# A change to a kernel

A Trainium2 kernel in Tile. Each change is traced through the code before it is run; then its result is given, and at the end why.

## The inputs

From the reference program:

~~~python
D_MODEL = 1024
BATCH = 1
SEQ = 256
DEPTH = 2
MLA_HEADS = 8
MLA_NOPE = 64
MLA_ROPE = 32
MLA_QK = MLA_NOPE + MLA_ROPE
MLA_V = 64
MLA_Q_RANK = 384
MLA_KV_RANK = 256
ROPE_BASE = 10000.0
Q_BLOCK = 128
GLA_HEADS = 4
GLA_DK = 64
GLA_DV = 128
GLA_GATE_RANK = 16
GLA_TAU = 16.0
GLA_CHUNK = 64
S5_CH = 512
S5_GROUP = 16
S5_GROUPS = S5_CH // S5_GROUP
S5_STATE = 64
S5_DT_MIN = 0.001
S5_DT_MAX = 0.1
N_BRANCH = 3
BRANCH_W = 512
D_FF = 4 * D_MODEL
EPS = 1e-6
IN_SIZES = (MLA_Q_RANK, MLA_KV_RANK, MLA_ROPE,
            GLA_HEADS * GLA_DK, GLA_HEADS * GLA_DK, GLA_HEADS * GLA_DV, GLA_GATE_RANK, GLA_HEADS * GLA_DV,
            S5_CH,
            N_BRANCH * D_MODEL)
D_IN = sum(IN_SIZES)
DEPTH_2 = 1
HEAD_DIM = 64
HEADS_PER_GROUP = 8
DILATED_GROUPS = ((128, 1), (512, 4), (2048, 16))
N_GROUPS = len(DILATED_GROUPS)
N_ATTN_HEADS = N_GROUPS * HEADS_PER_GROUP
ATTN_W = N_ATTN_HEADS * HEAD_DIM
ATTN_OUT_W = HEADS_PER_GROUP * HEAD_DIM
BLOCK = 128
RMS_EPS = 1e-6
def setup_inputs(seed=0):
    out = dict(first_inputs(seed))
    for name, value in second_inputs(seed + 1).items():
        if name != "x":
            out[name + "_2"] = value
    return out
def setup_inputs(seed=0):
    import zlib
    import numpy as np
    out = dict(_drawn_inputs(seed))
    spreads = {}
    factors = {'mla_q_norm_g': 8.0,
     'mla_kv_norm_g': 8.0,
     'mla_q_head_g': 8.0,
     'mla_k_head_g': 8.0,
     'gla_b_gate': 2.752,
     'gla_out_g': 5.876,
     's5_lam_re': 64.0,
     's5_b_re': 3.423,
     's5_b_im': 3.375,
     's5_c_re': 3.444,
     's5_c_im': 3.448,
     's5_b_glu': 48.772,
     'gate_b': 8.0,
     'rel_bias_table_2': 8.005,
     'b_glu_2': 18.075,
     'b_dw_2': 9.731,
     'b_conv_ln_2': 18.719,
     'b_conv_out_2': 12.407,
     'g_post_ffn_2': 8.524,
     'g_pre_mix_2': 6.216,
     'g_conv_ln_2': 6.663,
     'g_post_mix_2': 7.252}
    for name, (base, spread) in spreads.items():
        noise = np.random.default_rng([zlib.crc32(name.encode()), seed]).standard_normal(out[name].shape)
        drawn = base * np.exp(spread * noise) if base else spread * noise
        out[name] = __import__('jax').numpy.asarray(drawn.astype(out[name].dtype))
    for name, factor in factors.items():
        out[name] = (out[name] * factor).astype(out[name].dtype)
    return out
~~~

## The kernel

This version passes the check below. Parts that the changes do not touch are left out, as marked.

~~~python
import math
from contextlib import ExitStack
import numpy as np
import concourse.bass as bass
import concourse.tile as tile
from concourse import mybir
from concourse._compat import with_exitstack
F32 = mybir.dt.float32
F32R = mybir.dt.float32r
U32 = mybir.dt.uint32
AF = mybir.ActivationFunctionType
OP = mybir.AluOpType
AX = mybir.AxisListType
P = 128
S = 256
D = 1024
EPS = 1e-6
NEG = -1e30
BIG = 3.0e38
PI = math.pi
# ... lines 21 to 24 left out
TWO_PI_LO = 2.0 * math.pi - 6.28125
GELU_C = math.sqrt(2.0 / math.pi)
# ... lines 27 to 34 left out
def _pp_cols():
    cols, n = {}, 0
    for l in range(2):
        for name, w in _PP1:
            cols[name, l] = (n, n + w)
            n += w
    for name, w in _PP2:
        cols[name] = (n, n + w)
        n += w
    return cols, n
PP_COLS, PP_N = _pp_cols()
_CST = [("ident", 128), ("ones", 128), ("cmask", 256), ("gmask", 128), ("reset", 256), ("iota", 64),
        ("cos", 32), ("sin", 32)]
CST_COLS = {}
# ... lines 49 to 53 left out
def f_blocks(w, l, c0, nk, n=1):
    return [(w, l, k, c0 + P * j, c0 + P * (j + 1)) for j in range(n) for k in range(nk)]
def t_blocks(w, l, ks, c0, c1):
    return [(w, l, k, c0, c1) for k in ks]
# ... lines 58 to 61 left out
    return out
def blk_w(b):
    return b[1] if b[0] is None else b[4] - b[3]
class Plan:
# ... lines 66 to 71 stand in the diff
        self.items.append((blocks, fn))
    def do(self, fn):
        self.items.append((None, fn))
    def step(self, gen, n=1, pri=0):
# ... lines 76 to 88 left out
    def units(self):
        return [b for b, _ in self.items if b is not None]
# ... lines 91 to 104 left out
def make(k, tc, ins, out, dbg=None):
    nc = tc.nc
    plan = Plan()
    k.nc, k.tc = nc, tc
    plan.tc = tc
    def split(H, L, src, scale=None):
        if scale is None:
            nc.scalar.activation(H, src, AF.Copy)
            nc.vector.tensor_sub(L, src, H)
        else:
            nc.scalar.activation(H, src, AF.Copy, scale=scale)
            nc.vector.scalar_tensor_tensor(L, src, scale, H.bitcast(F32), op0=OP.mult, op1=OP.subtract)
    def mm_f(ps, H, L, aH, aL, nk, off=0, m=P):
        for i in range(nk):
            w = slice((off + i) * m, (off + i + 1) * m)
            nc.tensor.matmul(ps, H[:, w], aH[:, i, :], start=(i == 0), stop=False)
            nc.tensor.matmul(ps, H[:, w], aL[:, i, :], start=False, stop=False)
            nc.tensor.matmul(ps, L[:, w], aH[:, i, :], start=False, stop=(i == nk - 1))
    def mm_t(ps, aH, aL, ki, t, H, L, cols, start, stop):
# ... lines 124 to 130 stand in the diff
        o = sm(n, f"rsq{n}") if out is None else out
        nc.gpsimd.tensor_tensor(o, m, k.mhalf[:, 0:1].to_broadcast([P, n]), op=OP.pow)
        return o
    def mm_tile():
        return k.ps_mm.tile([P, 512], F32, tag="mm", name="mm")
    def acc_tile():
        return k.ps_acc.tile([P, 512], F32, tag="acc", name="acc")
    def tr_tile():
        return k.ps_tr.tile([P, 512], F32, tag="tr", name="tr")
    def t4(name="t4", shape=(P, 1024), dt=F32):
        return k.main.tile(list(shape), dt, tag="t4", name=name)
    def t2(name="t2", shape=(P, 512), dt=F32):
        return k.main.tile(list(shape), dt, tag="t2", name=name)
    def t1(name="t1", shape=(P, 256), dt=F32):
        return k.main.tile(list(shape), dt, tag="t1", name=name)
    def behind(first, second):
        tc.add_manual_dep(second.ins, first.ins.name,
                          mybir.DependencyInfo(mybir.DependencyClass.Sync, mybir.DependencyReason.DATA))
    def dump(name, ap):
        if dbg is not None and name in dbg:
            nc.sync.dma_start(dbg[name], ap)
    def dump_x(name):
        if dbg is not None and name in dbg:
            for t in range(2):
                nc.sync.dma_start(dbg[name][:, t, :], k.xt[t])
    k.__dict__.update(split=split, mm_f=mm_f, mm_t=mm_t, sm=sm, rsq=rsq, mm_tile=mm_tile,
                      behind=behind, acc_tile=acc_tile, tr_tile=tr_tile, t4=t4, t2=t2, t1=t1, dump=dump, dump_x=dump_x)
    return plan
def norm_rs(k, ss, eps=EPS * D):
    m = k.sm(1, "nm")
    k.nc.vector.tensor_scalar(m, ss[:, 0:1], ss[:, 1:2], eps, op0=OP.add, op1=OP.add)
    return k.rsq(m, 1)
def transpose_half(k, t, q, src, g, dst):
    nc = k.nc
    ts = slice(t * P, (t + 1) * P)
    ps = {"m": k.mm_tile, "a": k.acc_tile, "t": k.tr_tile}[NT[2 * t + q]]()
    for j in range(4):
        c = q * 4 + j
        nc.tensor.transpose(ps[:, j * P:(j + 1) * P], src[:, c * P:(c + 1) * P], k.ident)
    H, L, i = dst(4 * q)
    if g is None:
        k.split(H[:, i:i + 4, ts], L[:, i:i + 4, ts], ps.rearrange("p (c n) -> p c n", c=4))
    else:
        for j in range(4):
            k.split(H[:, i + j, ts], L[:, i + j, ts], ps[:, j * P:(j + 1) * P], g[:, 4 * q + j:4 * q + j + 1])
def sumsq(k, src_half, ss, h):
    junk = k.nrm.tile([P, 512], F32, tag="junk", name="junk")
    k.nc.scalar.activation(junk, src_half, AF.Square, accum_out=ss[:, h:h + 1])
def raw_pair(k):
# ... lines 180 to 182 left out
def pair_of(h):
    return lambda c: (h[0], h[1], c)
def x_half(t, h, k):
    return k.xt[t][:, h * 512:(h + 1) * 512]
def residual_raw(k, t, accs, scale, g, dst):
    nc = k.nc
    with k.tc.high_priority(PRI_N):
        for h in range(2):
            xs = x_half(t, h, k)
            if scale is None:
# ... lines 193 to 195 left out
            transpose_half(k, t, h, k.xt[t], g, dst)
def token_ss(k, t):
    ss = k.sm(2, f"ss{t}")
    for h in range(2):
        sumsq(k, x_half(t, h, k), ss, h)
    return ss
def norm_full(k, t, rsn, ss, gb, dst):
    nc = k.nc
    rs = norm_rs(k, ss)
    nc.vector.tensor_scalar(rsn[:, t:t + 1], rs, math.sqrt(D), None, op0=OP.mult)
    xn = k.nrm.tile([P, D], F32, tag="xn", name="xn")
    nc.vector.scalar_tensor_tensor(xn, k.xt[t], rsn[:, t:t + 1], gb, op0=OP.mult, op1=OP.mult)
    for q in range(2):
        transpose_half(k, t, q, xn, None, dst)
def row_tile(k, i, name):
    gb = k.t4(name)
    k.nc.sync.dma_start(gb, k.ins["rows"][i:i + 1, :].partition_broadcast(P))
    return gb
def post_residual(k, t, accs, gb, eps=EPS * D):
    nc = k.nc
    ss = k.sm(2, "ssp")
# ... lines 217 to 220 left out
    sumsq(k, accs[0], ss, 0)
    scaled(0)
    sumsq(k, accs[1], ss, 1)
    rs = norm_rs(k, ss, eps)
    scaled(1)
    for h in range(2):
        xs = x_half(t, h, k)
        nc.vector.scalar_tensor_tensor(xs, ag[h], rs, xs, op0=OP.mult, op1=OP.add)
        yield h, slice(h * 512, (h + 1) * 512), xs
def spill_x(k, t):
    k.nc.sync.dma_start(k.xd[t], k.xt[t])
def full_norm(k, st, row, h):
    gb = row_tile(k, row, "gnorm")
    st.rsn = k.small.tile([P, 2], F32, tag="rsn", name="rsn")
    for t in range(2):
        norm_full(k, t, st.rsn, token_ss(k, t), gb, pair_of(h))
    st.hrs = k.small.tile([P, 2], F32, tag="hrs", name="hrs")
    k.nc.vector.tensor_scalar(st.hrs, st.rsn, 0.5, None, op0=OP.mult)
def load_x(k, src):
    k.xt = []
    for t in range(2):
        x = k.t4(f"x{t}")
        k.nc.sync.dma_start(x, src[t])
        k.xt.append(x)
def new_h(k):
    hH = k.act.tile([P, 8, S], F32R, tag="hH", name="hH")
    hL = k.act.tile([P, 8, S], F32R, tag="hL", name="hL")
    return hH, hL
def s5_setup(k, l, st):
    nc = k.nc
    pp = k.pp
# ... lines 252 to 255 left out
    def raw(name, i):
# ... lines 257 to 259 left out
    st.c, st.cs = raw("s5c", 2), raw("s5cs", 3)
    b, bs = raw("s5b", 0), raw("s5bs", 1)
# ... lines 262 to 272 left out
    st.f, st.r, st.ET, st.F = f, r, {}, {}
# ... lines 274 to 308 left out
    st.EL = sp.tile([P, 2, 4, 16, 2], F32, tag="EL", name="EL")
    for c in range(2):
        nc.scalar.activation(st.EL[:, 0, :, :, c], LR, AF.Copy)
        nc.scalar.activation(st.EL[:, 1, :, :, c], LI, AF.Copy, scale=(-1.0, 1.0)[c])
    for x, c in ((st.c, 1), (st.cs, 0)):
        xv = x.rearrange("p (j c) i -> p c j i", c=2)[:, c]
        nc.scalar.activation(xv, xv, AF.Copy, scale=-1.0)
    st.b, st.bs = b, bs
# ... lines 317 to 319 left out
    nc.vector.tensor_tensor(bu, bs, bcl(kb[:, 1], 16), op=OP.mult)
    nc.vector.tensor_add(b, bt, bu)
    for c in range(2):
        nc.scalar.activation(bs.rearrange("p (j c) i -> p c j i", c=2)[:, c],
                             b.rearrange("p (j c) i -> p c j i", c=2)[:, 1 - c], AF.Copy)
    yield
def s5_powers(k, st, name, nk, x, xs, ct, op):
    nc = k.nc
    js = slice(8 * ct, 8 * ct + 8)
    def lam(c):
        return bcl4(st.EL[:, c, 0:nk].rearrange("p k j c -> p (j c) k", c=2)[:, js], 16)
    o = k.t2(name, (P, 8, nk, 16))
    t = k.t2(name + "t", (P, 8, nk, 16))
    nc.vector.tensor_tensor(o, bck(x[:, js], nk), lam(0), op=OP.mult)
    nc.vector.tensor_tensor(t, bck(xs[:, js], nk), lam(1), op=OP.mult)
    nc.vector.tensor_tensor(o, o, t, op=op)
    return o
def s5_expand(k, dst, src):
    for g in range(2):
        rows, cols = slice(64 * g, 64 * g + 64), slice(16 * g, 16 * g + 16)
        k.nc.scalar.activation(dst[rows, :, :, cols], src[rows], AF.Copy)
def s5_tile_prep(k, st, ct):
    nc = k.nc
    js = slice(8 * ct, 8 * ct + 8)
    ep = k.s5ep
    s5_expand(k, ep[:, :, 0:1], st.b[:, js].unsqueeze(2))
    s5_expand(k, ep[:, :, 1:4], s5_powers(k, st, "s5e", 3, st.b, st.bs, ct, OP.add))
    epq = ep.rearrange("p (q c) s i -> p q c (s i)", c=2)
    for hq in range(2):
        ps = k.tr_tile()
        for qq in range(2):
            for c in range(2):
                nc.tensor.transpose(ps[:, (2 * qq + c) * P:(2 * qq + c + 1) * P], epq[:, 2 * hq + qq, c], k.ident)
        E = k.main.tile([P, 2, 2, P], F32, tag="gt", name="ET")
        nc.scalar.activation(E.rearrange("p a b c -> p (a b c)"), ps, AF.Copy)
        st.ET[2 * ct + hq] = E
    yield
    st.F[ct] = s5_powers(k, st, "s5f", 4, st.c, st.cs, ct, OP.subtract)
    s5_expand(k, k.s5F[:, :, 0:1], st.c[:, js].unsqueeze(2))
    s5_expand(k, k.s5F[:, :, 1:5], st.F[ct])
    Fq = k.s5F.rearrange("p (q c) s i -> p q c (s i)", c=2)
    ps = k.tr_tile()
    for c in range(2):
        for q in range(4):
            nc.tensor.matmul(ps[32 * q:32 * q + 32, 0:128], epq[:, q, c, 0:32], Fq[:, q, c, 0:128],
                             start=(c == 0), stop=(c == 1))
    for q in range(4):
        r32 = slice(32 * q, 32 * q + 32)
        nc.scalar.activation(k.W[r32, ct, :, r32], ps[r32, 0:128].rearrange("p (a b) -> p a b", a=4), AF.Copy)
    yield
def s5_tables(k, st):
    nc = k.nc
    def v(name):
# ... lines 373 to 394 left out
    st.Sn = k.t4("Sn", (P, 16, 64))
    nc.scalar.activation(st.Sn, rm, AF.Sin, scale=-TWO_PI_DN)
    nc.scalar.activation(ph, rm, AF.Sin, scale=PI)
    nc.scalar.activation(ph, ph, AF.Square)
    nc.scalar.activation(ph, ph, AF.Copy, scale=-2.0, bias=1.0)
    st.C = ph
    nc.vector.tensor_tensor(rm, bcm(k.reset[:, 0:64], 16), bcl(r4, 64), op=OP.mult)
    st.D = rm
    yield
def s5_tile_run(k, l, st, ct, prep):
    nc = k.nc
    js = slice(4 * ct, 4 * ct + 4)
    ps = k.tr_tile()
    for q in range(4):
        for kk in range(4):
            nc.tensor.matmul(ps[32 * kk:32 * kk + 32, 64 * q:64 * q + 64], k.ident[:, 32 * q:32 * q + 32],
                             st.su[:, ct, 3 - kk, :], start=True, stop=True)
    us = k.t1("s5us", (P, 4, 64))
    nc.scalar.activation(us.rearrange("p a b -> p (a b)"), ps[:, :S], AF.Copy)
    ps = k.acc_tile()
    for q in range(4):
        E = st.ET[2 * ct + q // 2][:, q % 2]
# ... lines 417 to 429 left out
    for c in range(2):
        nc.vector.tensor_tensor_scan(g[:, c], st.D[:, js].rearrange("p q n -> p (q n)"), a[:, c], 0.0,
# ... lines 432 to 440 left out
    F = st.F.pop(ct)
    if not prep:
        s5_expand(k, k.s5F[:, :, 1:5], F)
    ps = k.acc_tile()
    su = st.su[:, ct].rearrange("p s n -> p (s n)")
# ... lines 446 to 459 left out
    for ct in range(4):
# ... lines 461 to 466 left out
    st.y = k.t4("s5y", (P, 4, S))
    for ct in range(4):
# ... lines 469 to 480 left out
    st.g2 = k.t4("s5g2", (P, 4, S))
    nc.vector.scalar_tensor_tensor(st.g2, w, 1.0, y, op0=OP.add, op1=OP.mult)
    st.gH = k.t4("s5gH", (P, 4, S), F32R)
    st.gL = k.t4("s5gL", (P, 4, S), F32R)
    k.split(st.gH, st.gL, st.g2, 0.5)
    st.oH = k.t4("s5oH", (P, 4, S), F32R)
    st.oL = k.t4("s5oL", (P, 4, S), F32R)
def s5_glu_tile(k, l, st, n, H, L, off):
    nc = k.nc
    ps = k.mm_tile()
# ... lines 491 to 496 left out
def gla(k, l, st):
    nc = k.nc
    pp = k.pp
    bg = pp("bgate", l)
    ps = k.acc_tile()
# ... lines 502 to 530 left out
    ps = k.tr_tile()
    for tt in range(2):
# ... lines 533 to 537 left out
    for par in range(2):
        ps = k.acc_tile()
        psv = ps.rearrange("p (a b c) -> p a b c", a=2, b=2)
        rows = slice(64 * par, 64 * par + 64)
        for tt in range(2):
# ... lines 543 to 545 left out
        for tt in range(2):
# ... lines 547 to 568 left out
    st.goH = k.t4("goH", (P, 4, S), F32R)
    st.goL = k.t4("goL", (P, 4, S), F32R)
# ... lines 571 to 574 left out
    for par in range(2):
        rows = slice(64 * par, 64 * par + 64)
        todo = [(tt, T, half) for tt in range(2) for T in range(2) for half in range(2)]
        for tt, T, half in todo:
# ... lines 579 to 582 left out
        for tt, T, half in todo:
# ... lines 584 to 588 left out
    for tt in range(2):
        ss = k.sm(4, "gss")
# ... lines 591 to 610 left out
    ps = k.tr_tile()
# ... lines 612 to 619 left out
    st.rs = k.small.tile([P, 4], F32, tag="mla_rs", name="mla_rs")
    k.rsq(m, 4, st.rs)
    st.rs2 = k.small.tile([P, 4], F32, tag="mla_rs2", name="mla_rs2")
# ... lines 623 to 625 left out
    ps = k.tr_tile()
# ... lines 627 to 630 left out
    st.ssk = k.sm(2, "ssk")
# ... lines 632 to 634 left out
    st.kr = k.small.tile([P, 2, 32], F32, tag="kr", name="kr", bufs=1)
# ... lines 636 to 644 left out
    st.gA, st.gB = [], []
# ... lines 646 to 657 left out
def mla_q_evac(k, l, st, t, ps):
# ... lines 659 to 662 left out
    ss = k.sm(4, "qss")
    nc.vector.tensor_reduce(ss, sq, axis=AX.X, op=OP.add)
    nc.vector.tensor_scalar(ss, ss, st.rs2[:, t:t + 1], 1.0 / 96, op0=OP.mult, op1=OP.mult)
    nc.vector.tensor_scalar(ss, ss, EPS, None, op0=OP.add)
# ... lines 667 to 671 left out
    rb = k.small.tile([P, 4, 32], F32, tag="ropeb", name="ropeb")
# ... lines 673 to 678 left out
def mla_kv_evac(k, l, st, t, ps, v):
# ... lines 680 to 683 left out
    ss = k.sm(4, "kss")
    nc.vector.tensor_reduce(ss, sq, axis=AX.X, op=OP.add)
# ... lines 686 to 693 left out
    nc.scalar.activation(v, psv[:, :, 64:128], AF.Copy, scale=st.rs[:, 2 + t:3 + t])
    return kn
def mla_attn(k, l, st, hf):
    nc = k.nc
    scale = 96.0 ** -0.5
    for pr in range(2):
        qk = []
        for src, g in ((st.qn[hf], "qhg"), (st.kn[hf], "khg")):
            ps = k.tr_tile()
            for hh in range(2):
                for t in range(2):
                    nc.tensor.transpose(ps[0:96, (2 * hh + t) * P:(2 * hh + t + 1) * P],
                                        src[t][:, 2 * pr + hh, :], k.ident)
            dst = k.t2("mla_T", (P, 2, S))
            nc.scalar.activation(dst[0:96].rearrange("p a b -> p (a b)"), ps[0:96], AF.Copy,
                                 scale=k.pp(g, l)[0:96, :])
            qk.append(dst)
        yield
        qT, kT = qk
        po = k.acc_tile()
        pb = []
        for hh in range(2):
            ps = k.acc_tile()
# ... lines 717 to 735 left out
        for hh in range(2):
            pt = k.tr_tile()
            for b in range(3):
                nc.tensor.transpose(pt[:, b * P:(b + 1) * P], pb[hh][:, b * P:(b + 1) * P], k.ident)
            pTs.append(k.t2("mla_pT"))
            last = nc.scalar.activation(pTs[hh][:, 0:384], pt[:, 0:384], AF.Copy)
        yield
        for j, (o, cs) in enumerate((((slice(0, S)), slice(0, S)), (slice(P, S), slice(S, 3 * P)))):
            for hh in range(2):
                k.behind(last, nc.tensor.matmul(po[64 * hh:64 * hh + 64, o], st.v[:, j, 4 * hf + 2 * pr + hh, :],
                                                pTs[hh][:, cs], start=(j == 0), stop=(j == 1)))
        yield
        k.split(st.moH[:, 2 * hf + pr], st.moL[:, 2 * hf + pr], po[:, 0:S])
        yield
class TAcc:
    def __init__(self, k, n, hold=None):
        self.k, self.n, self.hold = k, n, HOLD if hold is None else hold
        self.accs = [[k.acc_tile() for _ in range(2)] for _ in range(2)]
        self.held = []
    def mm(self, u, t, aH, aL, ki, H, L, hs=(0, 1)):
        for h in hs:
            self.k.mm_t(self.accs[t][h], aH, aL, ki, t, H, L, slice(h * 512, (h + 1) * 512),
                        u == 0, u == self.n - 1)
    def unit(self, u, aH, aL, ki, H, L):
        self.mm(u, 0, aH, aL, ki, H, L)
        if u < self.n - self.hold:
            self.mm(u, 1, aH, aL, ki, H, L)
        else:
            self.held.append((u, 1, aH, aL, ki, H, L))
    def finish(self):
        for h in range(2):
# ... lines 767 to 773 stand in the diff
        def run(H, L):
            if u == 0:
                box["ps"] = [k.acc_tile(), k.acc_tile()]
            for j in range(2):
                aH, aL, i = src()(2 * u + j)
                k.mm_t(box["ps"][0], aH, aL, i, 0, H, L, slice(512 * j, 512 * j + 512),
                       u == 0 and j == 0, u == 3 and j == 1)
            held.append((u, H, L))
            if u == 3:
                evac(0, box["ps"][0])
                for uu, HH, LL in held:
                    for j in range(2):
                        aH, aL, i = src()(2 * uu + j)
                        k.mm_t(box["ps"][1], aH, aL, i, 1, HH, LL, slice(512 * j, 512 * j + 512),
                               uu == 0 and j == 0, uu == 3 and j == 1)
                evac(1, box["ps"][1])
        return run
# ... lines 791 to 798 stand in the diff
        H, L = k.t4("fH4", (P, 4, S), F32R), k.t4("fL4", (P, 4, S), F32R)
        for n in range(4):
            hid[n] = (H[:, n:n + 1], L[:, n:n + 1])
        hid["4"] = H, L
    H, L = hid["4"]
    ts = slice(t * P, (t + 1) * P)
    ps = k.tr_tile()
# ... lines 806 to 811 stand in the diff
        k.mm_f(ps[:, :S], H, L, st.hH, st.hL, nk)
        with k.tc.high_priority(PRI_E):
            evac(ps)
    plan.unit(blocks, run)
def plan_layer(k, plan, l, st, st_next, row_next):
    nc = k.nc
    def gv_evac(t, ps):
        if t == 0:
            st.gv = k.t4("gv", (P, 2, 512))
        nc.scalar.activation(st.gv[:, t], ps, AF.Copy, scale=st.rsn[:, t:t + 1])
# ... lines 822 to 828 stand in the diff
        th = k.t2("grth")
        nc.scalar.activation(th, ps, AF.Tanh, scale=st.hrs[:, t:t + 1])
        nc.vector.scalar_tensor_tensor(st.sr[:, t], th, 1.0, ps, op0=OP.add, op1=OP.mult)
    t_cols(k, plan, st, "gr", "w_in", l, C_GR, gr_evac, lambda: st.raw, gains)
    def su_evac(n):
        def run(ps):
            if n == 0:
                st.su = k.t4("su", (P, 4, 4, 64))
            nc.scalar.activation(st.su[:, n], ps[:, :S].rearrange("p (n s) -> p s n", s=4), AF.Copy)
        return run
    def kg_evac(ps):
        st.kg = k.t1("kg")
        nc.scalar.activation(st.kg[0:64], ps[0:64, :S], AF.Copy)
    def gqk_evac(name, n, scale):
        def run(ps):
            if n == 0:
                setattr(st, name, k.t2(name, (P, 2, S)))
            nc.scalar.activation(getattr(st, name)[:, n], ps[:, :S], AF.Copy, scale=scale)
        return run
    def lat_evac(name, gname, n):
        def run(ps):
            H = k.main.tile([P, 1, S], F32R, tag="lat", name=name + "H")
            L = k.main.tile([P, 1, S], F32R, tag="lat", name=name + "L")
            k.split(H[:, 0], L[:, 0], ps[:, :S], k.pp(gname, l)[:, n:n + 1])
# ... lines 853 to 858 left out
    st.gt = {}
    st.cqH, st.cqL, st.cqsq, st.ckvH, st.ckvL, st.ckvsq = {}, {}, {}, {}, {}, {}
    def gate_evac(b, n):
        def evac(ps):
# ... lines 863 to 865 left out
            nc.scalar.activation(st.gt[b, n // 2][:, n % 2], ps[:, :S], AF.Tanh, scale=0.5,
                                 bias=k.pp("gateb", l)[:, i:i + 1])
        return evac
    st.mrg = {}
    st.mH, st.mL = {}, {}
    order = []
    def br(b, n2):
        w, src = (("w_br_mla", "mo"), ("w_br_gla", "go"), ("w_br_s5", "o"))[b]
# ... lines 874 to 876 left out
        def run(H, L):
            aH, aL = getattr(st, src + "H"), getattr(st, src + "L")
            ps = k.mm_tile()
            for j in range(2):
                k.mm_f(ps[:, j * S:(j + 1) * S], H, L, aH, aL, 4, 4 * j)
# ... lines 882 to 889 left out
            if mode == 2:
                mH = k.t2("mH", (P, 2, S), F32R)
                mL = k.t2("mL", (P, 2, S), F32R)
                k.split(mH, mL, m, 0.5)
# ... lines 894 to 927 left out
    st.qn, st.kn = {}, {}
    fns = {"glu": glu, "uq": uq, "ukv": ukv}
    def cols(name, c0, evac):
# ... lines 931 to 958 left out
    box = {}
# ... lines 960 to 973 left out
    def norm2():
# ... lines 975 to 980 left out
        st.hH, st.hL = h
        st.r2 = k.small.tile([P, 2], F32, tag="r2", name="r2")
        for t in range(2):
            ss = token_ss(k, t)
# ... lines 985 to 1000 left out
    def ff1(n):
        def evac(ps):
# ... lines 1003 to 1005 left out
            hH = k.t1("fH", (P, 1, S), F32R)
            hL = k.t1("fL", (P, 1, S), F32R)
# ... lines 1008 to 1010 left out
    def ff2(n):
        def run(H, L):
            if n == 0:
                box["f"] = TAcc(k, 32)
            hH, hL = hid.pop(n)
# ... lines 1016 to 1021 left out
    nxt = 0
# ... lines 1023 to 1037 left out
        nx.raw = raw_pair(k)
# ... lines 1039 to 1044 left out
        nx.hH, nx.hL = h
# ... lines 1046 to 1048 left out
    st.hb = k.small.tile([P, 4], F32, tag="hb", name="hb")
# ... lines 1050 to 1057 left out
    st.cv = k.main.tile([P, 8, S], F32, tag="cv", name="cv")
# ... lines 1059 to 1087 left out
def tok_bcast(k, v):
    nc = k.nc
    ps = k.acc_tile()
    for t in range(2):
        dg = k.small.tile([P, P], F32, tag="diag", name="diag", bufs=1)
        nc.vector.tensor_scalar(dg, k.ident, v[:, t:t + 1], None, op0=OP.mult)
        nc.tensor.matmul(ps[:, t * P:(t + 1) * P], k.ones, dg, start=True, stop=True)
    return ps
# ... lines 1096 to 1101 left out
    ps = k.tr_tile()
# ... lines 1103 to 1108 left out
def conv_ln(k, st):
    nc = k.nc
    cv = [st.cv[:, 4 * i:4 * i + 4] for i in range(2)]
    ps = chan_sum(k, cv, True)
# ... lines 1113 to 1120 left out
    ps = chan_sum(k, sq, False)
# ... lines 1122 to 1125 left out
    rb = tok_bcast(k, rs)[:, :S]
    yield
    st.cH = [k.t4("cH", (P, 4, S), F32R) for _ in range(2)]
    st.cL = [k.t4("cL", (P, 4, S), F32R) for _ in range(2)]
    for h, c in enumerate(cv):
        nc.vector.tensor_tensor(c, c, bcm(rb, 4), op=OP.mult)
# ... lines 1132 to 1145 left out
    ps = k.tr_tile()
# ... lines 1147 to 1152 left out
def attn2(k, st, sp):
# ... lines 1154 to 1156 left out
    rows = [slice(64 * i, 64 * i + 64) for i in hs]
# ... lines 1158 to 1167 left out
        ps = [k.acc_tile() for _ in hs]
# ... lines 1169 to 1190 left out
    for g in range(3):
        pT = []
        for i in hs:
# ... lines 1194 to 1197 left out
            last = nc.scalar.activation(pT[i][:, 0:384].rearrange("p (b c) -> p b c", b=3)[:, :, ::-1],
# ... lines 1199 to 1209 left out
def plan_second(k, plan, st):
    nc = k.nc
    Q0, K0, V0, A0, G0, ZA, ZC = 0, 1536, 3072, 4608, 5632, 6656, 7680
    st.v2, st.q, st.k, st.u = {}, {}, {}, {}
    def gains(u):
        return [k.pp("gpre")[:, i:i + 1] for i in (2 * u, 2 * u + 1)]
    def v_cols(g):
        def evac(t, ps):
# ... lines 1218 to 1227 left out
    def glu_a(i):
        def evac(ps):
# ... lines 1230 to 1232 left out
    def glu_gate(i):
        def evac(ps):
# ... lines 1235 to 1241 left out
    def qk_unit(nm, c0, tl, key, scale):
        def evac(ps):
# ... lines 1244 to 1247 left out
            nc.scalar.activation(o, ps[:, :S].rearrange("p (t c) -> p t c", t=2) if nm == "q" else ps[:, :S],
                                 AF.Copy, scale=scale)
            (st.q if nm == "q" else st.k)[key] = d
        f_unit(k, plan, st, f_blocks("w_in_2", 0, c0 + tl * P, 8), evac)
    def z_unit(d, c0, n):
        def evac(ps):
# ... lines 1254 to 1256 left out
        f_unit(k, plan, st, f_blocks("w_in_2", 0, c0 + n * P, 8), evac)
    za, zc, mm, m1, box = {}, {}, {}, {}, {}
    def merge(n2):
# ... lines 1260 to 1263 left out
        k.split(mH, mL, a, 0.5)
# ... lines 1265 to 1278 left out
    def conv_out(n):
        def run(H, L):
# ... lines 1281 to 1288 left out
            nc.scalar.activation(x, ps[:, :S], AF.Identity, bias=k.pp("bconv")[:, n:n + 1])
# ... lines 1290 to 1296 left out
    def mix(n):
        def run(H, L):
            if n == 0:
                box["a"] = TAcc(k, 8)
                load_x(k, k.xd)
            mH, mL = mm.pop(n)
            box["a"].unit(n, mH, mL, 0, H, L)
        plan.unit(t_blocks("w_mix_out_2", 0, (n,), 0, D), run)
    def heads():
        st.aoH = k.t4("aoH", (P, 4, S), F32R)
        st.aoL = k.t4("aoL", (P, 4, S), F32R)
# ... lines 1308 to 1314 left out
    for tok in SCHED2.split():
# ... lines 1316 to 1319 left out
            plan.drain(*chains[tok[1:]])
        else:
            fns[name](int(n))
    def norm2():
# ... lines 1324 to 1350 stand in the diff
            nc.vector.tensor_mul(s, ps[:, :S], st.rsB)
            nc.scalar.activation(s, s, AF.Silu)
            sg[i] = s
        f_unit(k, plan, st, f_blocks("w_ffn_in_2", 0, i * P, 8), evac)
    def ffu(i):
        def evac(ps):
            s = sg.pop(i)
            nc.vector.tensor_tensor(s, ps[:, :S], s, op=OP.mult)
            hH = k.t1("fH", (P, 1, S), F32R)
            hL = k.t1("fL", (P, 1, S), F32R)
            k.split(hH[:, 0], hL[:, 0], s)
            hid[i] = (hH, hL)
        f_unit(k, plan, st, f_blocks("w_ffn_in_2", 0, FFN_H + i * P, 8), evac)
    def ffo(i):
        def run(H, L):
            if i == 0:
                box["f"] = TAcc(k, 22)
            hH, hL = hid.pop(i)
            box["f"].unit(i, hH, hL, 0, H, L)
        plan.unit(t_blocks("w_ffn_out_2", 0, (i,), 0, D), run)
    def g4_evac(t, ps):
        sg["4", t] = k.t2("ffs4")
        nc.scalar.activation(sg["4", t], ps, AF.Silu, scale=st.rsn[:, t:t + 1])
    def u4_evac(t, ps):
        s = sg.pop(("4", t))
# ... lines 1376 to 1382 stand in the diff
        ffu(i)
        for _ in range(2 if i < 7 else 1):
            ffo(nxt)
            nxt += 1
    ffo(21)
    def fin():
        a = box["f"]
        gb = row_tile(k, 1, "gpost")
        nc.vector.tensor_scalar(gb, gb, math.sqrt(D), None, op0=OP.mult)
        for t in range(2):
            if t:
                a.finish()
            with k.tc.high_priority(PRI_M):
                for _, cs, xs in post_residual(k, t, a.accs[t], gb, st.eps2[:, t:t + 1]):
                    nc.sync.dma_start(k.out[t * P:(t + 1) * P, cs], xs)
    plan.do(fin)
AHEAD = 3
PRI_W = 1
PRI_E = 1
# ... lines 1402 to 1409 stand in the diff
    "g2_3 g2_4 a !s g2_0 g2_1 a a a a a g2_6 a a a glu0 a uq1 glu1 a g2_7 b2_0 g2_5 b2_1 ukv1 b b g0_6 b b b g0_0 "
    "b2_2 b b g0_1 g0_4 g0_2 b2_3 b g0_3 !a b !b g0_7 g0_5",
    "kg gk0 gq0 su0 su1 su3 su2 s s cq0 gq1 s l gk1 s s l s cq1 s cq2 s l l s g2_0 ckv0 l ckv1 l s s s g2_1 t l t "
    "s g2_2 g2_3 l uq0 ukv0 l l a !s glu0 a !l a g2_4 a glu1 a g2_7 a g2_5 g2_6 a b2_0 b2_1 b2_2 uq1 a b2_3 ukv1 "
# ... lines 1414 to 1427 left out
def build_plan(k, tc, ins, out, dbg=None):
    plan = make(k, tc, ins, out, dbg)
    k.ins, k.out = ins, out
    sts = [K(), K(), K()]
    plan.do(lambda: first(k, sts[0]))
    plan_layer(k, plan, 0, sts[0], sts[1], 3)
    plan_layer(k, plan, 1, sts[1], sts[2], 4)
    plan_second(k, plan, sts[2])
    return plan
def first(k, st):
    nc = k.nc
    k.xt = [k.t4(f"x{t}") for t in range(2)]
    nc.sync.dma_start(k.ident, k.ins["cst"][:, 0:P])
    for t in range(2):
        for h in range(2):
            nc.sync.dma_start(x_half(t, h, k), k.ins["x"][t * P:(t + 1) * P, h * 512:(h + 1) * 512])
        if t == 0:
            nc.sync.dma_start(k.ppt[:, 0:8], k.ins["pp"][:, 0:8])
    nc.vector.memset(k.mhalf, -0.5)
    nc.gpsimd.memset(k.am, 0.0)
    nc.gpsimd.memset(k.W, 0.0)
    nc.gpsimd.memset(k.s5ep, 0.0)
    nc.gpsimd.memset(k.s5F, 0.0)
    st.raw = raw_pair(k)
    for t in range(2):
        for q in range(2):
            transpose_half(k, t, q, k.xt[t], None, st.raw)
def second(k, st):
    nc = k.nc
    nc.sync.dma_start(k.ppt[:, 8:], k.ins["pp"][:, 8:])
    nc.sync.dma_start(k.cst[:, P:], k.ins["cst"][:, P:])
    nc.sync.dma_start(k.wg, k.ins["wg"])
    h = new_h(k)
    full_norm(k, st, 2, h)
    st.hH, st.hL = h
    for name, l in (("outg", 0), ("outg", 1), ("gateb", 0), ("gateb", 1), ("bglug", None), ("wdw", None)):
        nc.vector.tensor_scalar(k.pp(name, l), k.pp(name, l), 0.5, None, op0=OP.mult)
_SMALL_INS = ["x", "cst", "pp", "wg", "s5p", "oneh", "rtab", "rows"]
@with_exitstack
def tile_kernel(ctx: ExitStack, tc: tile.TileContext, wst, x, cst, pp, wg, s5p, oneh, rtab, rows, out, dbg=None):
    nc = tc.nc
    k = K()
    ins = dict(x=x, cst=cst, pp=pp, wg=wg, s5p=s5p, oneh=oneh, rtab=rtab, rows=rows)
    plan = build_plan(k, tc, ins, out, dbg)
    pool = lambda name, bufs=1, **kw: ctx.enter_context(tc.tile_pool(name=name, bufs=bufs, **kw))
    PS = bass.MemoryType.PSUM
    const = pool("const")
    k.small = pool("small", 2)
    k.s5p = pool("s5p")
    k.act = pool("act")
    wraw = pool("wraw", 3)
    whl = pool("whl", 4)
# ... lines 1480 to 1482 left out
    k.tr_y = k.acc_tile
    k.dram = pool("dr", 1, space=bass.MemoryType.DRAM)
    k.xd = k.dram.tile([2, P, D], F32, tag="xd", name="xd")
    k.cst = const.tile([P, CST_N], F32, name="cst")
    k.ppt = const.tile([P, PP_N], F32, name="ppt")
# ... lines 1488 to 1491 left out
    def ppf(name, l=None):
        a, b = PP_COLS[name] if l is None else PP_COLS[name, l]
        return k.ppt[:, a:b]
    k.pp = ppf
    mstack = ctx.enter_context(ExitStack())
    lay = mstack.enter_context(tc.tile_pool(name="lay", bufs=1, reuse_waits="tile"))
# ... lines 1498 to 1500 left out
    k.s5F = lay.tile([P, 8, 5, 32], F32, name="s5F")
# ... lines 1502 to 1505 left out
        def tile(self, shape, dt, tag, name):
            return self.pool.tile(shape, dt, tag=tag, name=name, bufs=self.bufs[tag])
# ... lines 1508 to 1513 left out
        def tile(self, shape, dt, tag, name):
            if tag == "xn":
                return k.t4(name)
            return k.t2(name)
    k.nrm = Nrm()
    units = plan.units()
    offs, o = [], 0
    for b in units:
# ... lines 1522 to 1554 stand in the diff
def _rel_bucket(d):
    f = np.float32
    df = np.maximum(d, 1).astype(f)
    large = 16 + (np.log(df / f(16)) / f(math.log(2048 / 16)) * f(16)).astype(np.int32)
    return np.where(d < 16, d, np.minimum(large, 31))
def _constants():
    f = np.float32
    c = np.zeros((P, CST_N), f)
    def put(name, a):
        lo, hi = CST_COLS[name]
        c[:, lo:hi] = a
    i = np.arange(P)
    put("ident", np.eye(P, dtype=f))
# ... lines 1568 to 1586 left out
def _pack(inp):
    f = np.float32
    A = {n: np.asarray(v) for n, v in inp.items()}
    def cols(v):
        return v.reshape(-1, P).T
    pp = np.zeros((P, PP_N), f)
    def put(key, a):
        lo, hi = PP_COLS[key]
        pp[:a.shape[0], lo:hi] = a
    for l in range(2):
        for nm, src in (("n1g", "norm1_g"), ("n2g", "norm2_g"), ("gateb", "gate_b"), ("qg", "mla_q_norm_g"),
                        ("kvg", "mla_kv_norm_g"), ("bgate", "gla_b_gate"), ("bglu", "s5_b_glu"),
                        ("outg", "gla_out_g")):
            put((nm, l), cols(A[src][l]))
        put(("d", l), cols(A["s5_d"][l].reshape(-1)))
        for nm, src in (("qhg", "mla_q_head_g"), ("khg", "mla_k_head_g")):
            v = np.ones((96, 1), f)
            v[:64, 0] = A[src][l][:64]
            put((nm, l), v)
        for nm, src in (("qrow", "mla_q_head_g"), ("krow", "mla_k_head_g")):
            put((nm, l), np.broadcast_to(A[src][l][64:96], (P, 32)))
        for nm, src in (("lre", "s5_lam_re"), ("lim", "s5_lam_im")):
            put((nm, l), A[src][l].reshape(16, P).T)
        put(("ldt", l), np.repeat(A["s5_log_dt"][l].reshape(16, 2).T, 64, axis=0))
    for nm, src in (("gpre", "g_pre_mix_2"), ("gffn", "g_pre_ffn_2"), ("bdw", "b_dw_2"), ("gln", "g_conv_ln_2"),
                    ("bln", "b_conv_ln_2"), ("bconv", "b_conv_out_2")):
        put(nm, cols(A[src][0]))
    put("bglua", cols(A["b_glu_2"][0][:D]))
    put("bglug", cols(A["b_glu_2"][0][D:]))
# ... lines 1616 to 1624 left out
    return {
        "x": A["x"].reshape(S, D),
        "cst": cst,
        "pp": pp,
# ... lines 1629 to 1639 left out
def _stream(inp):
    A = {n: np.asarray(v) for n, v in inp.items()}
    parts = []
    for blocks in _unit_order():
        row = []
        for b in blocks:
            if b[0] is None:
                row.append(np.zeros((P, b[1]), np.float32))
            else:
                w, l, r, c0, c1 = b
# ... lines 1650 to 1670 left out
~~~

## The check

Each version is built for the chip and then run in the instruction-level simulator with its race detector on. The run must end, and the outputs must be finite and agree with the reference within bounds. A version can fail by a data race, a semaphore race, a deadlock, NaN or inf, wrong values, a read of memory that it has not written, or a refusal by the build. The simulator fills memory that was never written with NaN and refuses most reads of bytes that still belong to an earlier tile. Tile gives a tile its slot at its first write; tiles of one tag take their slots in the order in which the code first writes them, while other ready work may be reordered; a deadlock over slots is found when the kernel is built.

## Change 1, to the kernel above

~~~diff
--- before.py
+++ after.py
@@ -66,6 +66,7 @@
     def __init__(self):
         self.items = []
         self.scales = {}
+        self.late = set()
     def unit(self, blocks, fn, scale=None):
         if scale is not None:
             self.scales[len(self.units())] = scale
@@ -124,7 +125,7 @@
         tt = slice(t * P, (t + 1) * P)
         nc.tensor.matmul(ps, aH[:, ki, tt], H[:, cols], start=start, stop=False)
         nc.tensor.matmul(ps, aH[:, ki, tt], L[:, cols], start=False, stop=False)
-        nc.tensor.matmul(ps, aL[:, ki, tt], H[:, cols], start=False, stop=stop)
+        k.last_mm = nc.tensor.matmul(ps, aL[:, ki, tt], H[:, cols], start=False, stop=stop)
     def sm(n, name="sm"):
         return k.small.tile([P, n], F32, tag=name, name=name)
     def rsq(m, n, out=None):
@@ -767,7 +768,7 @@
             for a in self.held:
                 self.mm(*a, hs=(h,))
         self.held = []
-def t_cols(k, plan, st, name, w, l, c0, evac, src, gains=None, after=None):
+def t_cols(k, plan, st, name, w, l, c0, evac, src, gains=None, after={}):
     held = []
     box = {}
     def fn(u):
@@ -791,8 +792,8 @@
     for u in range(4):
         plan.unit(t_blocks(w, l, (2 * u, 2 * u + 1), c0, c0 + 512), fn(u),
                   None if gains is None else lambda u=u: gains(u))
-        if u == 0 and after is not None:
-            plan.do(after)
+        if u in after:
+            plan.do(after[u])
 def hid4(k, hid, t, r):
     nc = k.nc
     if t == 0:
@@ -806,6 +807,9 @@
     for n in range(4):
         nc.tensor.transpose(ps[:, n * P:(n + 1) * P], r[:, n * P:(n + 1) * P], k.ident)
     k.split(H[:, :, ts], L[:, :, ts], ps.rearrange("p (c n) -> p c n", c=4))
+def behind_last(k, fn):
+    with k.tc.issue_after(k.last_mm.ins):
+        fn()
 def f_unit(k, plan, st, blocks, evac, nk=8):
     def run(H, L):
         ps = k.mm_tile()
@@ -822,7 +826,7 @@
     def gains(u):
         return [k.pp("n1g", l)[:, i:i + 1] for i in (2 * u, 2 * u + 1)]
     t_cols(k, plan, st, "gv", "w_in", l, C_GV, gv_evac, lambda: st.raw, gains,
-           (lambda: second(k, st)) if l == 0 else None)
+           {0: lambda: second(k, st)} if l == 0 else {})
     def gr_evac(t, ps):
         if t == 0:
             st.sr = k.t4("sr", (P, 2, 512))
@@ -1324,27 +1328,33 @@
         a = box["a"]
         gb = row_tile(k, 0, "gpost")
         nc.vector.tensor_scalar(gb, gb, math.sqrt(D), None, op0=OP.mult)
-        h = new_h(k)
-        for t in range(2):
-            if t:
-                a.finish()
+        st.hH, st.hL = h = new_h(k)
+        st.rsn = k.small.tile([P, 2], F32, tag="rsn", name="rsn")
+        st.eps2 = k.small.tile([P, 2], F32, tag="eps2", name="eps2")
+        def tile_chain(t):
             with k.tc.high_priority(PRI_M):
                 for q, _, _ in post_residual(k, t, a.accs[t], gb):
                     transpose_half(k, t, q, k.xt[t], k.pp("gffn"), pair_of(h))
-        st.hH, st.hL = h
-        st.rsn = rsn = k.small.tile([P, 2], F32, tag="rsn", name="rsn")
-        st.eps2 = k.small.tile([P, 2], F32, tag="eps2", name="eps2")
-        for t in range(2):
+        def tile_stats(t):
             ss = token_ss(k, t)
-            nc.vector.tensor_scalar(rsn[:, t:t + 1], norm_rs(k, ss), math.sqrt(D), None, op0=OP.mult)
+            nc.vector.tensor_scalar(st.rsn[:, t:t + 1], norm_rs(k, ss), math.sqrt(D), None, op0=OP.mult)
             nc.vector.tensor_scalar(ss[:, 0:1], ss[:, 0:1], ss[:, 1:2], EPS * D, op0=OP.add, op1=OP.add)
             nc.vector.tensor_scalar(st.eps2[:, t:t + 1], ss[:, 0:1], EPS, None, op0=OP.mult)
-        rb = tok_bcast(k, rsn)
+        box["chain"], box["stats"] = tile_chain, tile_stats
+        tile_chain(0)
+        a.finish()
+    def norm2_second():
+        box["chain"](1)
+        box["stats"](0)
+    def norm2_rows():
+        rb = tok_bcast(k, st.rsn)
         st.rsB = k.t1("rsB")
         nc.scalar.activation(st.rsB, rb[:, :S], AF.Copy)
         k.dump_x("xm")
     plan.do(norm2)
     hid, sg = {}, {}
+    n0 = len(plan.units())
+    plan.late |= {n0 + 1, n0 + 2, n0 + 3}
     def ffg(i):
         def evac(ps):
             s = k.t1("ffs")
@@ -1376,7 +1386,9 @@
         nc.vector.tensor_tensor(s, ps, s, op=OP.mult)
         hid4(k, hid, t, s)
     for c0, evac in ((0, g4_evac), (FFN_H, u4_evac)):
-        t_cols(k, plan, st, "ff", "w_ffn_in_2", 0, c0, evac, lambda: pair_of((st.hH, st.hL)))
+        t_cols(k, plan, st, "ff", "w_ffn_in_2", 0, c0, evac, lambda: pair_of((st.hH, st.hL)),
+               after={} if c0 else {AT: lambda: behind_last(k, norm2_second), 2: lambda: box["stats"](1)})
+    plan.do(norm2_rows)
     nxt = 0
     for i in range(4, 22):
         ffg(i)
@@ -1402,8 +1414,10 @@
 CV = (0, 0, 1, 1)
 CONV_A = (3, 7, 11, 15, 19, 23, 27)
 NT = "mtmt"
+AT1 = 2
 PRI_N = 30
 PRI_M = 30
+AT = 1
 SCHED = (
     "su0 kg s s s su2 s su1 su3 gk0 s gq0 s gq1 s s cq0 gk1 l s cq2 s l s ckv0 l g1_1 ckv1 l s l s l l s cq1 s l "
     "s g1_2 g1_0 t s g1_4 t s l l l g1_6 g1_3 s s g1_7 !l g1_5 b1_0 s s b1_1 s b1_2 s s uq0 s b1_3 g2_2 ukv0 s "
@@ -1522,33 +1536,42 @@
         offs.append(o)
         o += P * sum(blk_w(x) for x in b)
     ready = {}
-    def fetch(i):
-        with tc.high_priority(PRI_W):
-            fetch_(i)
-    def fetch_(i):
-        n = sum(blk_w(x) for x in units[i])
-        raw = wraw.tile([P, 1024], F32, tag="raw", name="raw")
-        nc.sync.dma_start(raw[:, :n], bass.AP(tensor=wst.tensor, offset=wst.offset + offs[i], ap=[[n, P], [1, n]]))
-        H = whl.tile([P, 1024], F32R, tag="wH", name="wH")
-        L = whl.tile([P, 1024], F32R, tag="wL", name="wL")
-        if i in plan.scales:
-            lo = 0
-            for b, sc in zip(units[i], plan.scales[i]()):
-                hi = lo + blk_w(b)
-                k.split(H[:, lo:hi], L[:, lo:hi], raw[:, lo:hi], sc)
-                lo = hi
-        else:
-            k.split(H[:, :n], L[:, :n], raw[:, :n])
-        ready[i] = (H, L)
+    raws = {}
+    def load(n):
+        for i in range(len(raws), min(n, len(units))):
+            with tc.high_priority(PRI_W):
+                w = sum(blk_w(x) for x in units[i])
+                raws[i] = wraw.tile([P, 1024], F32, tag="raw", name="raw")
+                nc.sync.dma_start(raws[i][:, :w],
+                                  bass.AP(tensor=wst.tensor, offset=wst.offset + offs[i], ap=[[w, P], [1, w]]))
+    def divide(n):
+        for i in range(k.divided, min(n, len(units))):
+            with tc.high_priority(PRI_W):
+                w = sum(blk_w(x) for x in units[i])
+                H = whl.tile([P, 1024], F32R, tag="wH", name="wH")
+                L = whl.tile([P, 1024], F32R, tag="wL", name="wL")
+                if i in plan.scales:
+                    lo = 0
+                    for b, sc in zip(units[i], plan.scales[i]()):
+                        hi = lo + blk_w(b)
+                        k.split(H[:, lo:hi], L[:, lo:hi], raws[i][:, lo:hi], sc)
+                        lo = hi
+                else:
+                    k.split(H[:, :w], L[:, :w], raws[i][:, :w])
+                ready[i] = (H, L)
+            k.divided = i + 1
+    k.load, k.divide, k.divided = load, divide, 0
     done = 0
-    nxt = 0
     for blocks, fn in plan.items:
         if blocks is None:
             fn()
             continue
-        while nxt <= min(done + AHEAD, len(units) - 1):
-            fetch(nxt)
-            nxt += 1
+        for i in range(done + AHEAD + 1):
+            load(i + 1)
+            if i not in plan.late or i <= done:
+                divide(i + 1)
+            else:
+                break
         H, L = ready.pop(done)
         done += 1
         fn(H, L)
~~~

### Trace

1. The hunks in order.
   - `Plan` gains `self.late = set()`.
   - `mm_t` stores its third matmul as `k.last_mm`.
   - `t_cols` takes a dict `after` and runs `after[u]` behind unit u.
   - `behind_last` wraps a function in `issue_after(k.last_mm.ins)`.
   - The layer call passes `{0: second}` or `{}`.
   - `norm2` in `plan_second` becomes `tile_chain(0)`, `a.finish()`, and the deferred `norm2_second`, `stats(1)` and `norm2_rows`. It touches hH/hL, rsn, eps2, rsB and the acc, mm and tr banks.
   - `AT` and `AT1` are new constants.
   - `fetch` splits into `load` (tag raw, 3 slots) and `divide` (tags wH/wL, 4 slots).

2. Names. `k.last_mm` is assigned inside `make`, where `k` is the same object that `behind_last` receives. `AT = 1` sits at module level and is read only when `plan_second` runs. `AT1` is never read in the printed lines. `box` in the two lambdas is `plan_second`'s dict, because the lambdas are written there; `t_cols` keeps a separate local `box`. `norm2` stores `box["chain"]` and `box["stats"]` when it runs, and `plan.do(norm2)` stands before the units that call them. `{} if c0 else {...}` gives the dict to c0 = 0, the first call, so the keys are 1 and 2.

3. Does `n0` name the right units? It is taken after `plan.do(norm2)`, and the first `plan.unit` calls after it are the four of `t_cols` with c0 = 0. The functions defined in between add nothing until they are called. So g4 is n0..n0+3 and `late` is n0+1..n0+3. `plan.scales` is keyed by the same count.

4. The fetch loop, first trip: done = 0 and i runs 0..3. Each trip does `load(i+1)` then `divide(i+1)`, so units 0..3 are ready, as the old `nxt <= done + AHEAD` gave. Middle trips add one unit each, since `range(len(raws), ...)` and `range(k.divided, ...)` skip earlier work. At the end both use `min(n, len(units))`, so no index runs out.

5. The loop around n0.
   - done = n0-2: i = n0+1 is late and above done, so its raw is loaded and the loop breaks with units through n0 divided.
   - done = n0-1 and done = n0: the same break; unit n0 is ready for `ready.pop`.
   - done = n0+1: i = n0+1 satisfies `i <= done` and is divided; n0+2 is loaded, then break.
   - done = n0+2: n0+2 divided, n0+3 loaded.
   - done = n0+3: n0+3 divided, then n0+4..n0+6 loaded and divided.

   No pop misses its key. One undivided raw at a time fits three slots.

6. Can the weight slots lock? `held` keeps units n0..n0+3 alive until fn(3), and n0+4 is divided in code before fn(3). With 4 slots, wH of n0+4 must wait for the release of n0, which follows fn(3)'s t = 1 matmuls. Those need only n0..n0+3 and h, never n0+4. Earlier, n0+1 may wait for n0-3, which `TAcc` can hold until `a.finish()`; that call needs only mix weights already divided. The chain runs one way, so no cycle forms here.

7. Does the new PE edge close a cycle? After fn(1), `k.last_mm` is the t = 0 matmul of unit n0+1, j = 1. Every PE instruction in `norm2_second` must follow it; these are the transposes of `tile_chain(1)`. `last_mm` needs wH/wL of n0+1, `ps[0]`, and hH/hL columns 0:128. wH of n0+1 needs the slot of n0-3, free once `a.finish()` is through at the latest. `ps[0]` is dealt with next. Nothing among these waits for chain(1), so the edge is satisfiable. It is a same-engine order edge, and data waits are still made by dependency tracking.

8. Acc banks. The count of `ps_acc` is in left-out lines, but `TAcc` needs four. The mix `TAcc` first writes accs[0][0] and accs[0][1] before accs[1]. If exactly four exist, `ps[0]` at u = 0 needs one released by post_residual for t = 0, which is in `tile_chain(0)`, traced before. `ps[1]` is first written in fn(3) and can take the other of that pair. accs[1] stays live across u = 0 and u = 1, now longer than before, and is released by chain(1). The u4 pair then follows. `tok_bcast` takes its acc tile in `norm2_rows`, after both `t_cols` calls. Chain(1) itself uses `NT[2]` = "m" and `NT[3]` = "t", so it asks for no acc bank. No circular need appears.

9. Does the open accumulation in `ps[0]` survive the transposes of chain(1) between u = 1 and u = 2? The Trainium skill says a `first_mm` write clears the bits of its whole 2 KiB bank on the written quadrants. `ps[0]` is [P, 512] F32, exactly one bank, and the transposes write mm and tr tiles, other banks. The bits of `ps[0]` stay set, so u = 2 adds correctly.

10. Who writes h before it is read? fn(0)..fn(2) call `mm_t` with t = 0 only and read `aH[:, ki, 0:128]` for ki 0..5; fn(3) adds 6 and 7. `tile_chain(0)` wrote all eight chunks at `ts` = 0:128 with q = 0, 1. The t = 1 reads of 128:256 come only under `if u == 3`, after chain(1) was traced behind u = 1. `st.hH, st.hL = h` is set before any lambda `src()` runs.

11. Statistics. `evac(0, ...)` and `evac(1, ...)` are inside fn(3) and read `st.rsn[:, 0:1]` and `[:, 1:2]`. Column 0 is written by `stats(0)` behind u = 1, column 1 by `stats(1)` behind u = 2. Both use `token_ss` on `k.xt[t]` after that half's residual: chain(0) before stats(0), chain(1) before stats(1). `eps2` is complete before `fin`. The tags ss0 and ss1 are separate, and nm and rsq1 values are consumed within each call.

12. `st.rsB` now appears in `norm2_rows`, placed after the two `t_cols` and before `ffg(4)`. Its printed reader is the `ffg` evac. `g4_evac` uses rsn, and `u4_evac` multiplies `ps` by `s` without rsB. The t1 tile is therefore written before its first reader is traced.

13. Longer lives. `gb` (t4) and `xt` now last until chain(1) behind u = 1. The next printed t4 takers are in `hid4`, called from the second `t_cols`, after chain(1). The t2 junk tiles of the stats precede `ffs4`, which g4 writes in fn(3). First-write order per printed tag does not put a new taker ahead of a holder it depends on.

14. Weighing. No failure was found. The riskiest new access is fn(3)'s t = 1 read of hH with the `issue_after` edge behind it. It closes on `if u == 3` against `AT: ... norm2_second` with AT = 1, and on `last_mm` depending only on chain(0) data and divided weights. A remaining doubt is slot behaviour in pools whose counts are left out. The forecast is that the version passes.

Verdict before the run: it passes the check (chance of passing: 87 in 100).

### Result

The version passed the check. It also gave the right result on a Trainium2 chip.

## Why change 1 passed

A near version read memory that it had not written, or went out of bounds:

~~~text
RuntimeError: Attempt to read data for sbuf tensor rH_120 (id: 20) accessed memory that's uninitialized
~~~

From that version to this one (the hunks that bear on the fault; 6 others are left out):

~~~diff
--- before.py
+++ after.py
@@ -832,5 +827,5 @@
         return [k.pp("n1g", l)[:, i:i + 1] for i in (2 * u, 2 * u + 1)]
     t_cols(k, plan, st, "gv", "w_in", l, C_GV, gv_evac, lambda: st.raw, gains,
-           {AT1: lambda: behind_last(k, lambda: first_t(k, st, 1)), 2: lambda: second(k, st)} if l == 0 else {})
+           {0: lambda: second(k, st)} if l == 0 else {})
     def gr_evac(t, ps):
         if t == 0:
@@ -1472,12 +1464,7 @@
     nc.gpsimd.memset(k.s5F, 0.0)
     st.raw = raw_pair(k)
-    for n in (384, 384, 256):
-        ps = k.acc_tile()
-        nc.tensor.matmul(ps[:, 0:n], warm[:, 0:P], warm[:, 0:n], start=True, stop=True)
-    firsts = first_t(k, st, 0)
-    with k.tc.issue_after(firsts[0].ins):
-        k.divide(3)
-def first_t(k, st, t):
-    return [transpose_half(k, t, q, k.xt[t], None, st.raw) for q in range(2)]
+    for t in range(2):
+        for q in range(2):
+            transpose_half(k, t, q, k.xt[t], None, st.raw)
 def second(k, st):
     nc = k.nc
~~~

The riskiest place is the dict given to the first `t_cols`: `{AT: lambda: behind_last(k, norm2_second), 2: lambda: box["stats"](1)}`. With `AT = 1` its keys differ, so behind unit 1 `box["chain"](1)` writes hH/hL columns 128:256. `t_cols` reads them only under `if u == 3`, after `st.rsn` is complete too.

The near version shows what that constant prevents. Its gv call used `{AT1: ... first_t(k, st, 1) ..., 2: lambda: second(k, st)}`. `AT1 = 2` is printed in change 1, and no printed hunk of the near diff changes it. In a Python dict display the later of two equal keys wins, so `second` replaced the deferred `first_t`. `first` ran only `first_t(k, st, 0)`; nothing wrote tokens 128:256 of the raw pair. The message names `rH_120` uninitialized, which fits the t = 1 matmuls in unit 3; the reading instruction is not named, so that pair is likely.

Here `first` again loops `for t in range(2)` and the gv dict holds only key 0. The deciding rule comes from Python and the code; the simulator's refusal to read uninitialized memory exposed it.

The trace in hindsight. The forecast was right. Step 2 decided it by recording "so the keys are 1 and 2", and step 10 by following both token halves to their writers. Recounted: units through n0 are divided at done = n0-2, chunks 0..5 are read in units 0..2, and the three `late` positions come out as written. Step 13 is wrong about `xt`: it does not end at chain(1), because `stats(1)` reads `k.xt[1]` behind u = 2 and `post_residual` in `fin` reads and updates both x tiles, so they hold their t4 slots until `fin`, as before the change. The other steps stand. Steps 6, 8 and 13 rested on left-out lines: the value of `HOLD`, the acc bank count, and the t4 and t2 slot counts. The pass settles those doubts for the build: it found no slot deadlock. Step 2 noticed that `AT1` is unread but did not ask what a second entry under key 2 would do.

To carry over. When deferred work is stored in a dict keyed by a named constant beside a literal, evaluate the keys: equal keys silently drop the earlier entry, and with it the only writer of a tile half.
